# A change to a kernel

A Trainium2 kernel in Tile for eight cores. Each change is traced through the code before it is run; then its result is given, and at the end why.

## The inputs

From the reference program:

~~~python
D_MODEL = 1024
BATCH = 1
SEQ = 128
DEPTH = 2
DEC_BATCH = 1
DEC_SEQ = 512
PAST_LEN = 256
GRID_W = 64
MIX_WIDTH = D_MODEL
ATT_WIDTH = MIX_WIDTH // 2
CONV_WIDTH = MIX_WIDTH - ATT_WIDTH
N_ATT_HEADS = 4
V_HEAD_DIM = ATT_WIDTH // N_ATT_HEADS
QK_HEAD_DIM = V_HEAD_DIM // 2
N_CONV_GROUPS = 8
CONV_K = 3
ROPE_BASE = 10000.0
D_FF = 2816
N_EXPERTS = 8
TOP_K = 2
D_FF_EXPERT = 1408
N_DENSE = (DEPTH + 1) // 2
N_MOE = DEPTH // 2
N_MOD = 6
Q_BLOCK = 128
NORM_EPS = 1e-6
IN_COLS = 3 * ATT_WIDTH + 3 * CONV_WIDTH
kernel_name = 'hybrid_diffattn_shortconv_prefix_dit_step'
_drawn_inputs = setup_float32
def setup_float32(seed: int = 0) -> dict:
    key = jax.random.key(0)
    ks = jax.random.split(key, 21)
    f32 = jnp.float32
    def nrm(k, shape, s):
        return jax.random.normal(k, shape, f32) * s
    return {
        'x_prompt': nrm(ks[0], (BATCH, SEQ, D_MODEL), 1.0),
        'x_sample': nrm(ks[1], (DEC_BATCH, DEC_SEQ, D_MODEL), 1.0),
        'cache_k': nrm(ks[2], (DEC_BATCH, DEPTH, PAST_LEN, N_ATT_HEADS, 2, QK_HEAD_DIM), 1.0),
        'cache_v': nrm(ks[3], (DEC_BATCH, DEPTH, PAST_LEN, N_ATT_HEADS, V_HEAD_DIM), 1.0),
        'c': nrm(ks[4], (DEC_BATCH, D_MODEL), 1.0),
        'c_ctx': nrm(ks[5], (D_MODEL,), 1.0),
        'w_ada': nrm(ks[6], (DEPTH, D_MODEL, N_MOD * D_MODEL), 0.5 * D_MODEL ** -0.5),
        'b_ada': nrm(ks[7], (DEPTH, N_MOD * D_MODEL), 0.01),
        'norm_mix_g': 1.0 + nrm(ks[8], (DEPTH, D_MODEL), 0.02),
        'norm_ffn_g': 1.0 + nrm(ks[9], (DEPTH, D_MODEL), 0.02),
        'w_in': nrm(ks[10], (DEPTH, D_MODEL, IN_COLS), D_MODEL ** -0.5),
        'lambda_qk': nrm(ks[11], (DEPTH, 4, QK_HEAD_DIM), 0.1),
        'subln_g': 1.0 + nrm(ks[12], (DEPTH, V_HEAD_DIM), 0.02),
        'conv_w': nrm(ks[13], (DEPTH, CONV_K, CONV_WIDTH), CONV_K ** -0.5),
        'w_out': nrm(ks[14], (DEPTH, MIX_WIDTH, D_MODEL), MIX_WIDTH ** -0.5),
        'w_gu_dense': nrm(ks[15], (N_DENSE, D_MODEL, 2 * D_FF), D_MODEL ** -0.5),
        'w_down_dense': nrm(ks[16], (N_DENSE, D_FF, D_MODEL), D_FF ** -0.5),
        'w_router': nrm(ks[17], (N_MOE, D_MODEL, N_EXPERTS), D_MODEL ** -0.5),
        'w_gu_moe': nrm(ks[18], (N_MOE, N_EXPERTS, D_MODEL, 2 * D_FF_EXPERT), D_MODEL ** -0.5),
        'w_down_moe': nrm(ks[19], (N_MOE, N_EXPERTS, D_FF_EXPERT, D_MODEL), D_FF_EXPERT ** -0.5),
        'final_g': 1.0 + nrm(ks[20], (D_MODEL,), 0.02),
    }
def setup_float32(seed=0):
    import zlib
    import numpy as np
    out = dict(_drawn_inputs(seed))
    spreads = {}
    factors = {'norm_mix_g': 2.804,
     'norm_ffn_g': 3.576,
     'subln_g': 24.885,
     'final_g': 8.812,
     'cache_k': 8.0,
     'cache_v': 8.0}
    for name, (base, spread) in spreads.items():
        noise = np.random.default_rng([zlib.crc32(name.encode()), seed]).standard_normal(out[name].shape)
        drawn = base * np.exp(spread * noise) if base else spread * noise
        out[name] = __import__('jax').numpy.asarray(drawn.astype(out[name].dtype))
    for name, factor in factors.items():
        out[name] = (out[name] * factor).astype(out[name].dtype)
    return out
def setup_inputs():
    return {k: jnp.asarray(v).astype(jnp.bfloat16) for k, v in setup_float32(0).items()}
~~~

## The kernel

This version passes the check below. Parts that the changes do not touch are left out, as marked.

~~~python
import math
import numpy as np
import concourse.bass as bass
import concourse.tile as tile
from concourse import mybir
from concourse.libnrt import PhysicalAddress
from concourse.replica_groups import get_dma_mask_from_physical, logical_to_physical_core_id
AF = mybir.ActivationFunctionType
ALU = mybir.AluOpType
AX = mybir.AxisListType
BF = mybir.dt.bfloat16
F16 = mybir.dt.float16
F32 = mybir.dt.float32
I32 = mybir.dt.int32
GROUPS = [list(range(8))]
ALL = ("core_a", "core_b", "hbm")
EPS = 1e-6
CAP = 32
REST = 48
def input_shard_spec():
    return {
        "x_prompt": (None, ALL, None),
        "x_sample": (None, ALL, None),
        "c": (None, ALL),
        "c_ctx": (ALL,),
        "w_ada": (None, ALL, None),
        "w_down_dense": (None, ALL, None),
        "w_gu_moe": (None, ALL, None, None),
        "w_down_moe": (None, ALL, None, None),
    }
def _consts():
    c16 = np.zeros((128, 1024), np.float16)
    c16[:, 0:128] = np.eye(128)
    perm = np.zeros((128, 128))
    for base in (0, 32, 64, 96):
        for i in range(16):
            perm[base + 16 + i, base + i] = -1.0
            perm[base + i, base + 16 + i] = 1.0
    c16[:, 128:256] = perm
    tri = np.zeros((128, 128))
    for i in range(128):
        tri[i, i + 1:] = 1.0
    c16[:, 256:384] = tri
    c16[:, 384:640] = np.tile(np.arange(1, 33), 8)[None, :]
    c16[:, 640:1024] = np.tile(np.arange(33, 81), 8)[None, :]
    t = np.arange(512)
    freqs = (10000.0 ** (-np.arange(16, dtype=np.float64) / 16))
    row, col = t // 64, t % 64
    ang = np.zeros((64, 512))
    for d in range(64):
        ang[d] = (row if d < 32 else col) * freqs[d % 16]
    cs = np.zeros((128, 1024), np.float16)
    cs[0:64, 0:512] = np.cos(ang) * 0.125
    cs[64:128, 0:512] = np.cos(ang)
    cs[0:64, 512:1024] = np.sin(ang) * 0.125
    cs[64:128, 512:1024] = np.sin(ang)
    return c16, cs
def kernel(tc, ins, outs):
    from contextlib import ExitStack
    es = ExitStack()
    with es:
        es.enter_context(tc.manual_schedule())
        _body(tc, ins, outs, es, ExitStack)
def _body(tc, ins, outs, es, ExitStack):
    nc = tc.nc
    V, S, T = nc.vector, nc.scalar, nc.tensor
    y_p, y_s, new_k, new_v = outs
    c16_np, cs_np = _consts()
    c16_d = nc.inline_tensor(c16_np, name="c16")
    cs_d = nc.inline_tensor(cs_np, name="cs")
    arena = es.enter_context(tc.sbuf_pool(name="arena", bufs=1))
    st = es.enter_context(tc.sbuf_pool(name="st", bufs=1))
    wk = es.enter_context(tc.sbuf_pool(name="wk", bufs=2))
    early = ExitStack()
    wp = early.enter_context(tc.sbuf_pool(name="wp", bufs=1))
    mx = early.enter_context(tc.sbuf_pool(name="mx", bufs=1))
    big = es.enter_context(tc.psum_pool(name="big", bufs=2))
    sml = [es.enter_context(tc.psum_pool(name=f"sml{i}", bufs=1)) for i in range(4)]
    turn = [0]
    def pair(dt=F32, n=1024):
        return big.tile([128, n], dt, name="pair", tag="pair")
    def sbank(dt=F32, n=512, i=None):
        if i is None:
            i = turn[0] % 4
        turn[0] = i + 1
        return sml[i].tile([128, n], dt, name="sbank", tag="sbank")
    dma = nc.sync.dma_start
    SYNC = mybir.DependencyInfo(mybir.DependencyClass.Sync, mybir.DependencyReason.DATA)
    flight = []
    gates = []
    lim = [2.6]
    def load(out, in_, slow=False):
        d = dma(out=out, in_=in_)
        n = 2
        for s in out.shape:
            n *= s
        t = n / (180e3 if slow else 330e3)
        for g in gates:
            tc.add_manual_dep(d.ins, g.ins.name, SYNC, reason="paced load")
        gates.clear()
        acc = t
        for e, et in reversed(flight):
            acc += et
            if acc > lim[0]:
                tc.add_manual_dep(d.ins, e.ins.name, SYNC, reason="paced load")
                break
        flight.append((d, t))
        return d
    c16 = st.tile([128, 1024], F16, name="c16t")
    crow = wp.tile([2, 128], BF, name="crow")
    dma(out=crow[0:1, :], in_=ins["c_ctx"][:].unsqueeze(0))
    dma(out=crow[1:2, :], in_=ins["c"][:, :])
    ada = arena.tile([128, 2, 6144], BF, name="ada", offset=0)
    load(ada[:, 0, 0:2048], ins["w_ada"][0, :, 0:2048])
    xr = arena.tile([80, 1024], BF, name="xr", offset=61440)
    vrow = wp.tile([34, 128], BF, name="vrow")
    brow = wp.tile([96, 128], BF, name="brow")
    cs = wp.tile([128, 1024], F16, name="cst")
    S.preload_act_table_set("natural_log_exp_and_others")
    up = wp.tile([64, 2 + 128], F16, name="up")
    us = wp.tile([64, 2 + 512], F16, name="us")
    junk = st.tile([128, 512], F16, name="junk")
    nc.gpsimd.memset(up[:], 0.0)
    nc.gpsimd.memset(us[:], 0.0)
    nc.gpsimd.memset(junk[:], 0.0)
    gdma = nc.gpsimd.dma_start
    gdma(out=brow[:], in_=ins["b_ada"][:, :].rearrange("l (t p) -> (l t) p", p=128))
    gdma(out=vrow[0:16, :], in_=ins["norm_mix_g"][:, :].rearrange("l (t p) -> (l t) p", p=128))
    gdma(out=vrow[16:32, :], in_=ins["norm_ffn_g"][:, :].rearrange("l (t p) -> (l t) p", p=128))
    gdma(out=vrow[32:34, :], in_=ins["subln_g"][:, :])
    dma(out=c16[:, 0:128], in_=c16_d[:, 0:128])
    dma(out=xr[16:80, :], in_=ins["x_sample"][0])
    dma(out=xr[0:16, :], in_=ins["x_prompt"][0])
    dma(out=cs[:], in_=cs_d[:, :])
    pid = nc.sync.partition_id()
    hd = nc.sync.snap(pid // 2) if hasattr(nc.sync, "snap") else pid // 2
    win = [arena.tile([128, 8, 512], BF, name="win0", offset=24576), wp.tile([128, 8, 512], BF, name="win1")]
    ck = wp.tile([128, 2, 2, 64], BF, name="ck")
    cv = wp.tile([128, 2, 2, 128], BF, name="cv")
    def win_piece(l, j):
        src = ins["w_in"][l].rearrange("(k p) c -> p k c", p=128)
        if j < 6:
            o = (0, 512, 1024, 2048, 2560, 1536)[j]
            load(win[l][:, :, j * 64:(j + 1) * 64], src[:, :, bass.ds(pid * 64 + o, 64)], True)
        else:
            load(win[l][:, :, 384:512], src[:, :, bass.ds(hd * 128 + 1024, 128)], True)
    def load_ctx(l):
        load(ck[:, l], ins["cache_k"][0, l].rearrange("(t p) h s d -> p t (h s d)", p=128)[:, :, bass.ds(pid * 64, 64)], True)
        load(cv[:, l], ins["cache_v"][0, l].rearrange("(t p) h d -> p t (h d)", p=128)[:, :, bass.ds(hd * 128, 128)], True)
    cw_row = wp.tile([6, 64], BF, name="cw_row")
    dma(out=cw_row[:], in_=ins["conv_w"][:, :, :].rearrange("l j c -> (l j) c")[:, bass.ds(pid * 64, 64)])
    lq = wp.tile([128, 512], BF, name="lq")
    def loads_first(gate):
        lim[0] = 100.0
        gates.append(gate)
        win_piece(0, 0)
        gates.append(gate)
        win_piece(0, 1)
        gates.append(gate)
        load(ck[:, 0], ins["cache_k"][0, 0].rearrange("(t p) h s d -> p t (h s d)", p=128)[:, :, bass.ds(pid * 64, 64)], True)
        gates.append(gate)
        load(c16[:, 128:384], c16_d[:, 128:384])
        for j in (3, 4):
            gates.append(gate)
            win_piece(0, j)
    wr = st.tile([128, 8, 8], BF, name="wr")
    def loads_start(gate):
        lim[0] = 4.8
        gates.append(gate)
        win_piece(0, 6)
        win_piece(0, 5)
        load(cv[:, 0], ins["cache_v"][0, 0].rearrange("(t p) h d -> p t (h d)", p=128)[:, :, bass.ds(hd * 128, 128)], True)
        dma(out=lq[:], in_=ins["lambda_qk"][:, :, :].rearrange("l j d -> (l j d)").unsqueeze(0).to_broadcast([128, 512]))
        dma(out=c16[:, 384:1024], in_=c16_d[:, 384:1024])
        dma(out=wr[:], in_=ins["w_router"][0].rearrange("(k p) e -> p k e", p=128))
    wout = [arena.tile([128, 8, 1024], BF, name="wo0", offset=45056), wp.tile([128, 8, 1024], BF, name="wo1")]
    def load_wout(l):
        src = ins["w_out"][l].rearrange("(k p) c -> p k c", p=128)
        for q in (2, 3, 0, 1):
            load(wout[l][:, q * 2:q * 2 + 2, :], src[:, q * 2:q * 2 + 2, :])
    gu = wp.tile([128, 8, 704], BF, name="gu")
    wd = wp.tile([128, 3, 1024], BF, name="wd")
    def loads_mixer0(gate):
        gates.append(gate)
        for q in range(2):
            load(ada[:, 0, 2048 + q * 2048:4096 + q * 2048], ins["w_ada"][0, :, 2048 + q * 2048:4096 + q * 2048])
        load_wout(0)
        gsrc = ins["w_gu_dense"][0].rearrange("(k p) c -> p k c", p=128)
        load_gu(0, 2)
    def load_gu(q0, q1, gate=None):
        if gate:
            gates.append(gate)
        gsrc = ins["w_gu_dense"][0].rearrange("(k p) c -> p k c", p=128)
        for q in range(q0, q1):
            k = slice(q * 2, q * 2 + 2)
            load(gu[:, k, 0:352], gsrc[:, k, bass.ds(pid * 352, 352)])
            load(gu[:, k, 352:704], gsrc[:, k, bass.ds(pid * 352 + 2816, 352)])
    mg = []
    def loads_dense(gate):
        gates.append(gate)
        load(wd[:, 0:2, :], ins["w_down_dense"][0, 0:256, :].rearrange("(k p) c -> p k c", p=128))
        load(wd[0:96, 2, :], ins["w_down_dense"][0, 256:352, :])
        for q in range(3):
            load(ada[:, 1, q * 2048:2048 + q * 2048], ins["w_ada"][1, :, q * 2048:2048 + q * 2048])
        for j in (0, 1, 6, 3, 4, 5):
            win_piece(1, j)
        load_ctx(1)
        load_wout(1)
    def load_mg(k0, k1, gate):
        gates.append(gate)
        for k in range(k0, k1):
            t_ = arena.tile([128, 2816], BF, name=f"mg{k}", offset=k * 5632)
            load(t_[:, 0:1408], ins["w_gu_moe"][0, 0, k * 128:(k + 1) * 128, 0:1408])
            load(t_[:, 1408:2816], ins["w_gu_moe"][0, 0, k * 128:(k + 1) * 128, 1408:2816])
            mg.append(t_)
    mdh = []
    def load_md(gate):
        gates.append(gate)
        md = arena.tile([128, 11, 1024], BF, name="md", offset=45056)
        mdh.append(md)
        src = ins["w_down_moe"][0, 0].rearrange("(k p) c -> p k c", p=128)
        for a, b in ((0, 2), (2, 4), (4, 6), (6, 8), (8, 10), (10, 11)):
            load(md[:, a:b, :], src[:, a:b, :])
    id16 = c16[:, 0:128]
    perm16 = c16[:, 128:256]
    tri16 = c16[:, 256:384]
    idbf = st.tile([128, 128], BF, name="idbf")
    id2 = st.tile([2, 2], BF, name="id2")
# ... lines 229 to 232 left out
    ones_bf = st.tile([128, 128], BF, name="ones_bf")
    V.memset(ones_bf[:], 1.0)
    ones16 = st.tile([128, 128], F16, name="ones16")
    V.memset(ones16[:], 1.0)
    epst = st.tile([128, 1], F32, name="epst")
    V.memset(epst[:], EPS)
    id32 = st.tile([128, 128], F32, name="id32")
    def warm(n, two=False):
        ps = pair() if two else sbank()
        for _ in range(n):
            T.matmul(ps[:, 0:512], lhsT=junk[:, 0:128], rhs=junk[:], start=True, stop=True)
    ps = sbank(BF, 1024)
    T.transpose(ps[:, 0:2], crow[:], id2[:])
    cT = st.tile([128, 2], F32, name="cT")
    V.tensor_copy(out=cT[:], in_=ps[:, 0:2])
    sgm = st.tile([128, 2], F32, name="sgm")
    S.activation(out=sgm[:], in_=cT[:], func=AF.Exp, scale=-1.0)
    V.tensor_scalar(out=sgm[:], in0=sgm[:], scalar1=1.0, scalar2=None, op0=ALU.add)
    V.reciprocal(out=sgm[:], in_=sgm[:])
    sc16 = st.tile([128, 2], F16, name="sc16")
    V.tensor_tensor(out=sc16[:], in0=cT[:], in1=sgm[:], op=ALU.mult)
    V.tensor_copy(out=idbf[:], in_=id16)
    modp = wp.tile([128, 192], F32, name="modp")
    modg = [arena.tile([128, 8, 32], F32, name="modg0", offset=63488),
            wp.tile([128, 8, 64], F32, name="modg1"), wp.tile([128, 8, 96], F32, name="modg2")]
    mods = st.tile([128, 96, 2], F32, name="mods")
    MR = ((0, 16), (16, 48), (48, 96))
    def exchange(dsts, srcs, patterns, kind="repeat", outs_=None):
        with tc.collective(replica_groups=GROUPS, shared_outs=outs_ or dsts, sems=len(dsts)) as cc:
            incs = [cc.remote_dma_broadcast_einops(d, s, remote_sem=cc.sems[i], **{kind: p})
                    for i, (d, s, p) in enumerate(zip(dsts, srcs, patterns))]
            for i, d in enumerate(dsts):
                cc.wait_inc(cc.sems[i], incs[i], acquire=[d])
    def mod_mms(i):
        t0, t1 = MR[i]
        ps = pair() if i == 1 else sbank()
        for t in range(t0, t1):
            l, tt = t // 48, t % 48
            T.matmul(ps[:, 2 * t:2 * t + 2], lhsT=ada[:, l, tt * 128:(tt + 1) * 128], rhs=sc16[:], start=True, stop=True)
        return ps
    def mod_copy(i, ps):
        t0, t1 = MR[i]
        return V.tensor_copy(out=modp[:, 2 * t0:2 * t1], in_=ps[:, 2 * t0:2 * t1])
    def mod_part(i):
        d = mod_copy(i, mod_mms(i))
        mod_send(i)
        return d
    def mod_send(i, cc=None):
        t0, t1 = MR[i]
        if cc is None:
            exchange([modg[i][:]], [modp[:, 2 * t0:2 * t1]], ["R p f -> S p R f"])
        else:
            inc = cc.remote_dma_broadcast_einops(modg[i][:], modp[:, 2 * t0:2 * t1], remote_sem=cc.sems[2], repeat="R p f -> S p R f")
            cc.wait_inc(cc.sems[2], inc, acquire=[modg[i][:]])
    def mod_fin(i):
        t0, t1 = MR[i]
        n = t1 - t0
        V.tensor_reduce(out=mods[:, t0:t1, :].rearrange("p t c -> p (t c)"),
                        in_=modg[i][:].rearrange("p r f -> p f r"), axis=AX.X, op=ALU.add)
        V.tensor_tensor(out=mods[:, t0:t1, :], in0=mods[:, t0:t1, :],
                        in1=bT[:, t0:t1].unsqueeze(2).to_broadcast([128, n, 2]), op=ALU.add)
    loads_first(mod_part(0))
    xT = st.tile([128, 8, 80], F32, name="xT")
# ... lines 296 to 302 left out
    for q in range(2):
        sqt[q] = wk.tile([128, 320], BF, name="sq", tag=f"sq{q}")
        S.activation(out=sqt[q][:], in_=ps[:, q * 320:q * 320 + 320], func=AF.Square)
    S.activation(out=xT[:].rearrange("p k t -> p (k t)"), in_=ps[:, 0:640], func=AF.Copy)
    vT = st.tile([128, 34], F32, name="vT")
    V.tensor_copy(out=vT[:], in_=pb_[:, 0:34])
    bT = st.tile([128, 96], F32, name="bT")
    V.tensor_copy(out=bT[:], in_=pb_[:, 128:224])
    A = st.tile([128, 4, 8, 5], F32, name="A")
    m5 = st.tile([128, 8, 8, 5], F32, name="m5")
    def bc(ap, n):
        sh = list(ap.shape)
        return ap.to_broadcast(sh[:-1] + [n])
    def make_Ap(i, l, m, goff):
        P = nc.gpsimd
        src = mods[:, l * 48 + m * 8:l * 48 + m * 8 + 8, :]
        gv = vT[:, goff:goff + 8].unsqueeze(2)
        for a_, b_, c_ in ((0, 1, 0), (1, 5, 1)):
            P.tensor_scalar(out=A[:, i, :, a_:b_], in0=bc(src[:, :, c_:c_ + 1], b_ - a_), scalar1=1.0, scalar2=None, op0=ALU.add)
        P.tensor_tensor(out=A[:, i], in0=A[:, i], in1=bc(gv, 5), op=ALU.mult)
    def make_A(i, l, m, goff):
        src = mods[:, l * 48 + m * 8:l * 48 + m * 8 + 8, :]
        gv = vT[:, goff:goff + 8].unsqueeze(2)
        for a_, b_, c_ in ((0, 1, 0), (1, 5, 1)):
            V.scalar_tensor_tensor(out=A[:, i, :, a_:b_], in0=bc(src[:, :, c_:c_ + 1], b_ - a_), scalar=1.0, in1=bc(gv, b_ - a_), op0=ALU.add, op1=ALU.mult)
    def make_m5(i, l, m, E=None):
        src = mods[:, l * 48 + m * 8:l * 48 + m * 8 + 8, :]
        for a_, b_, c_ in ((0, 1, 0), (1, 5, 1)):
            (E or V).tensor_copy(out=m5[:, i, :, a_:b_], in_=bc(src[:, :, c_:c_ + 1], b_ - a_))
    def g5(ap):
        return ap.unsqueeze(3).to_broadcast([128, ap.shape[1], 5, 16])
    def t5(ap):
        return ap.rearrange("p k (g t) -> p k g t", g=5)
    def mod(l, m):
        return mods[:, l * 48 + m * 8:l * 48 + m * 8 + 8, :]
    CR = ((0, 16, 0), (16, 80, 1))
    def square_half(half):
        ms = slice(half * 4, half * 4 + 4)
        sq = wk.tile([128, 320], BF, name="sq", tag=f"sq{half}")
        S.activation(out=sq[:], in_=xT[:, ms, :].rearrange("p k t -> p (k t)"), func=AF.Square)
        sqt[half] = sq
    def rstd(parts, scale):
        ps = sbank()
        n = parts[0].shape[-1]
        for i, p in enumerate(parts):
            T.matmul(ps[:, 0:n], lhsT=ones_bf[:], rhs=p, start=(i == 0), stop=(i == len(parts) - 1))
        rs = wk.tile([128, 320], F32, name="rs", tag="rs")
        S.activation(out=rs[:, 0:n], in_=ps[:, 0:n], func=AF.Ln, scale=scale, bias=epst[:])
        S.activation(out=rs[:, 0:n], in_=rs[:, 0:n], func=AF.Exp, scale=-0.5)
        return rs
    def stat_parts():
        return [sqt[h][:, k * 80:(k + 1) * 80] for h in range(2) for k in range(4)]
    KP = (slice(0, 2), slice(2, 5), slice(5, 8))
    def norm_mod(i, B, after=None):
        xa = wk.tile([128, 8, 80], F32, name="xa", tag="xa")
        for ms in (KP if i == 0 else [slice(0, 8)]):
            V.tensor_tensor(out=t5(xa[:, ms]), in0=t5(xT[:, ms]), in1=g5(A[:, i, ms]), op=ALU.mult)
        rs = rstd(stat_parts(), 1.0 / 1024)
        h = wk.tile([128, 8, 80], F16, name="h", tag="h")
        last = None
        pieces = [(ms, V) for ms in KP] if i < 3 else [(slice(0, 3), V), (slice(3, 6), V), (slice(6, 8), nc.gpsimd)]
        for ms, E in pieces:
            n = ms.stop - ms.start
            E.tensor_tensor(out=xa[:, ms], in0=xa[:, ms], in1=rs[:, 0:80].unsqueeze(1).to_broadcast([128, n, 80]), op=ALU.mult)
            last = E.tensor_tensor(out=t5(h[:, ms]), in0=t5(xa[:, ms]), in1=g5(m5[:, B, ms]), op=ALU.add)
        if after:
            after(last)
        return h
    hA = st.tile([128, 5120], F16, name="hA")
    hsA = hA[:, 0:4096].rearrange("p (k f) -> p k f", k=8)
    hpA = hA[:, 4096:5120].rearrange("p (k f) -> p k f", k=8)
    def gather_h(h):
        hsv = hsA.rearrange("p k (r f) -> p k r f", r=8)
        hpv = hpA.rearrange("p k (r f) -> p k r f", r=8)
        pt = "R p k f -> S p k R f"
        exchange([hsv[:, k] for k in KP] + [hpv], [h[:, k, 16:80] for k in KP] + [h[:, :, 0:16]], [pt] * 4)
    def resid(half, mv, g):
        ms = slice(half * 4, half * 4 + 4)
        tm = wk.tile([128, 4, 80], F32, name="tm", tag="tm")
        V.tensor_tensor(out=t5(tm[:]), in0=t5(mv), in1=g5(m5[:, g, ms]), op=ALU.mult)
        eng = V if half else nc.gpsimd
        eng.tensor_tensor(out=xT[:, ms, :], in0=xT[:, ms, :], in1=tm[:], op=ALU.add)
    lam = st.tile([128, 2], F32, name="lam")
    gsub = st.tile([128, 2], F32, name="gsub")
    cwT = wp.tile([64, 6], F32, name="cwT")
    dg = wp.tile([64, 6, 64], F16, name="dg")
    kT = [wp.tile([64, 768], F16, name=f"kT{l}") for l in range(2)]
    LI = [0.8 - 0.6 * math.exp(-0.3 * l) for l in range(2)]
    def small_prep():
        ps = sbank(BF, 1024)
        T.transpose(ps[0:64, 512:518], cw_row[:], idbf[0:6, 0:6])
        for t in range(2):
            T.transpose(ps[0:64, t * 128:(t + 1) * 128], ck[:, 0, t, :], idbf[:])
        V.tensor_copy(out=kT[0][:, 0:256], in_=ps[0:64, 0:256])
        V.tensor_copy(out=cwT[:], in_=ps[0:64, 512:518])
        nc.gpsimd.tensor_copy(out=id32[:], in_=id16)
        for j in range(6):
            V.tensor_scalar(out=dg[:, j, :], in0=c16[0:64, 0:64], scalar1=cwT[:, j:j + 1], scalar2=None, op0=ALU.mult)
    def lam_prep():
        P = nc.gpsimd
        lt = wp.tile([128, 4, 64], F32, name="lt")
        lqv = lq[:].rearrange("p (a two d) -> p a two d", two=2, d=64)
        P.tensor_tensor(out=lt[:], in0=lqv[:, :, 0, :], in1=lqv[:, :, 1, :], op=ALU.mult)
        le = st.tile([128, 4], F32, name="le")
        n = 64
        while n > 1:
            n //= 2
            P.tensor_tensor(out=lt[:, :, 0:n], in0=lt[:, :, 0:n], in1=lt[:, :, n:2 * n], op=ALU.add)
        S.activation(out=le[:], in_=lt[:, :, 0], func=AF.Exp)
        for l in range(2):
            P.tensor_tensor(out=lam[:, l:l + 1], in0=le[:, 2 * l + 1:2 * l + 2], in1=le[:, 2 * l:2 * l + 1], op=ALU.subtract)
            P.tensor_scalar(out=lam[:, l:l + 1], in0=lam[:, l:l + 1], scalar1=LI[l], scalar2=None, op0=ALU.subtract)
            P.tensor_scalar(out=gsub[:, l:l + 1], in0=vT[:, 32 + l:33 + l], scalar1=1.0 - LI[l], scalar2=None, op0=ALU.mult)
    def prep_k1():
        ps = sbank(BF, 1024)
        for t in range(2):
            T.transpose(ps[0:64, t * 128:(t + 1) * 128], ck[:, 1, t, :], idbf[:])
        V.tensor_copy(out=kT[1][:, 0:256], in_=ps[0:64, 0:256])
    kvo = st.tile([128, 2, 192], BF, name="kvo")
    convr = wp.tile([64, 8, 80], F16, name="convr")
    attr = wp.tile([128, 8, 80], F16, name="attr")
    def norm_rows(pe, z, n):
        V.reciprocal(out=z[:], in_=z[:])
        V.tensor_scalar(out=pe[:, 0:n], in0=pe[:, 0:n], scalar1=z[:], scalar2=None, op0=ALU.mult)
    def rows_T(pe, n, i):
        pt = sbank(F16, 1024, i)
        for j in range(n // 128):
            T.transpose(pt[:, j * 128:(j + 1) * 128], pe[:, j * 128:(j + 1) * 128], id16)
        return pt
    def mixer(l, h, hook=None, hook2=None, pre=None, mid=None):
        gather_h(h)
        outs_ = [attr[:], convr[:]] + ([modg[1][:]] if mid else [])
        with tc.collective(replica_groups=GROUPS, shared_outs=outs_, sems=3) as cc:
            mixer_body(l, cc, hook, hook2, pre, mid)
    def mixer_body(l, cc, hook, hook2, pre, mid):
# ... lines 438 to 442 left out
        def proj(dst, c0, n, src, ks=range(8)):
            mms = [T.matmul(dst, lhsT=w[:, k, c0:c0 + n], rhs=src[:, k, :], start=(k == 0), stop=(k == 7)) for k in ks]
            return mms[0]
# ... lines 446 to 453 left out
        u1 = mx.tile([128, 512], F16, name="u1", tag="u1")
        u2 = mx.tile([128, 512], F16, name="u2", tag="u2")
# ... lines 456 to 460 left out
        def gxs(a_, b_):
            proj(gx[:], 192, 128, hsA, range(a_, b_))
# ... lines 463 to 470 left out
        qs = mx.tile([64, 512], F16, name="qs", tag="qs")
        qp = mx.tile([64, 128], F16, name="qp", tag="qp")
        kp = mx.tile([64, 128], F16, name="kp", tag="kp")
        v16 = mx.tile([128, 640], F16, name="v16", tag="v16")
        xs = mx.tile([64, 640], F16, name="xs", tag="xs")
        S.activation(out=kT[l][:, 256:512], in_=ro[0][64:128, 0:256], func=AF.Copy)
        S.activation(out=qs[:, 0:256], in_=ro[0][0:64, 0:256], func=AF.Copy)
        V.tensor_copy(out=kT[l][:, 512:768], in_=ro[1][64:128, 0:256])
        V.tensor_copy(out=qs[:, 256:512], in_=ro[1][0:64, 0:256])
        def score(t):
            s1 = pair()
            T.matmul(s1[:, 0:512], lhsT=qs[:, t * 128:(t + 1) * 128], rhs=kT[l][:, 0:512], start=True, stop=True)
            T.matmul(s1[:, 512:768], lhsT=qs[:, t * 128:(t + 1) * 128], rhs=kT[l][:, 512:768], start=True, stop=True)
            return s1
        PT = mx.tile([128, 6, 512], F16, name="PT", tag="PT")
        PTp = mx.tile([128, 128], F16, name="PTp", tag="PTp")
        def put(eng, pt, t):
            dst, src = PT[:, :, t * 128:(t + 1) * 128], pt[:, 0:768].rearrange("p (j q) -> p j q", q=128)
            if eng is S:
                S.activation(out=dst, in_=src, func=AF.Copy)
            else:
                V.tensor_copy(out=dst, in_=src)
        def row_max(sc, n):
            nm = wk.tile([128, 1], F32, name="nm", tag="nm", bufs=4)
            V.tensor_reduce(out=nm[:], in_=sc, axis=AX.X, op=ALU.max, negate=True)
            return nm
        def row_exp(sc, nm, n):
            pe = mx.tile([128, 768], F16, name="pe", tag="pe", bufs=4)
            z = wk.tile([128, 1], F32, name="z", tag="z", bufs=4)
            S.activation(out=pe[:, 0:n], in_=sc, func=AF.Exp, bias=nm[:], accum_out=z[:])
            return pe, z
        def vals(t):
            for k in range(8):
                T.matmul(vs_[:, t * 128:(t + 1) * 128], lhsT=hsA[:, k, t * 128:(t + 1) * 128], rhs=w[:, k, 384:512], start=(k == 0), stop=(k == 7))
        gg = mx.tile([64, 512], F16, name="gg", tag="gg")
# ... lines 506 to 514 left out
        gg = mx.tile([64, 512], F16, name="gg", tag="gg")
        gbs = mx.tile([64, 640], F16, name="gbs", tag="gbs")
        pe0, z0 = row_exp(s0[:, 0:768], nm0, 768)
        S.activation(out=xs[:, 0:512], in_=gx[64:128, :], func=AF.Copy)
# ... lines 519 to 521 left out
        S.activation(out=gg[:], in_=gx[0:64, :], func=AF.Copy)
        nc.gpsimd.tensor_tensor(out=us[:, 1:513], in0=gg[:], in1=xs[:, 0:512], op=ALU.mult)
        S.activation(out=qp[:], in_=pr[0:64, 0:128], func=AF.Copy, scale=0.125)
        S.activation(out=kp[:], in_=pr[64:128, 0:128], func=AF.Copy)
        nm2 = row_max(s2[:, 0:768], 768)
# ... lines 527 to 542 left out
        S.activation(out=xs[:, 512:640], in_=p2[64:128, 0:128], func=AF.Copy)
        S.activation(out=gbs[:, 512:640], in_=p2[0:64, 128:256], func=AF.Copy)
# ... lines 545 to 550 left out
        S.activation(out=v16[:, 0:512], in_=vs_[:], func=AF.Copy)
        norm_rows(pe3, z3, 768)
        norm_rows(pep, zp, 128)
        for k in range(8):
            T.matmul(pr[:, 128:256], lhsT=hpA[:, k, :], rhs=w[:, k, 384:512], start=(k == 0), stop=(k == 7))
        T.matmul(pr[:, 256:320], lhsT=kp[:], rhs=c16[0:64, 0:64], start=True, stop=True)
        if mid:
            mid[0](1)
# ... lines 559 to 562 left out
        S.activation(out=PTp[:], in_=ptp[:, 0:128], func=AF.Copy)
# ... lines 564 to 566 left out
        def pv(t):
            op = po[t // 2][:, (t % 2) * 128:(t % 2) * 128 + 128]
            for j in range(6):
                lhs = cv[:, l, j, :] if j < 2 else v16[:, (j - 2) * 128:(j - 1) * 128]
                T.matmul(op, lhsT=lhs, rhs=PT[:, j, t * 128:(t + 1) * 128], start=(j == 0), stop=(j == 5))
        ato = mx.tile([128, 8, 80], F16, name="ato", tag="ato")
# ... lines 573 to 575 left out
        S.activation(out=ato[:, 0:4, 16:80], in_=po[0][:, 0:256].rearrange("p (r f) -> p r f", r=4), func=AF.Copy)
        S.activation(out=ato[:, :, 0:16], func=AF.Copy, in_=po[0][:, 256:384].rearrange("p (r f) -> p r f", r=8))
# ... lines 578 to 583 left out
        cvo = mx.tile([64, 8, 80], F16, name="cvo", tag="cvo")
        o = mx.tile([128, 320], F32, name="o", tag="o")
        o16 = mx.tile([128, 320], F16, name="o16", tag="o16")
        conv2 = mx.tile([128, 4, 80], F16, name="conv2", tag="conv2")
        if True:
# ... lines 589 to 594 left out
            for q in range(2):
                oq = o[:, q * 160:(q + 1) * 160]
                od = V.scalar_tensor_tensor(out=oq.rearrange("p (h t) -> p h t", h=2), in0=attr[:, 4 * q + 1:4 * q + 4:2, :], scalar=lam[:, l:l + 1], in1=attr[:, 4 * q:4 * q + 3:2, :], op0=ALU.mult, op1=ALU.add)
                sq = wk.tile([128, 320], BF, name="sqo", tag=f"sq{q}")
                S.activation(out=sq[:, 0:160], in_=oq, func=AF.Square)
                sqs.append(sq)
            if mid:
# ... lines 602 to 635 left out
    send = st.tile([128, 8, 8, 80], F16, name="send")
    recv = hA[:].rearrange("p (r m f) -> p r m f", r=8, m=8)
    def reduce_x(after):
# ... lines 639 to 641 left out
        for i, q in enumerate(qs_):
            n = (q.stop - q.start) * 80
            ps = sbank()
            for r in range(8):
                T.matmul(ps[:, 0:n], lhsT=id16, rhs=recv[:, r, q, :].rearrange("p m f -> p (m f)"), start=(r == 0), stop=(r == 7))
            V.tensor_tensor(out=xT[:, q, :], in0=xT[:, q, :], in1=ps[:, 0:n].rearrange("p (m t) -> p m t", t=80), op=ALU.add)
            if i == 1:
                square_half(0)
            if i == 3:
                square_half(1)
    def dense(h, hook, hooks2):
# ... lines 653 to 655 left out
        act = wp.tile([128, 3, 640], F16, name="act")
        for j in range(3):
# ... lines 658 to 673 left out
            sg = wk.tile([128, 640], F16, name="sg", tag="sg")
# ... lines 675 to 680 left out
        for m in range(8):
            if m % 2:
                i_ = m // 2 % 2 * 2
                sp = [sbank(i=i_)[:, 0:512], sbank(i=i_ + 1)[:, 0:128]]
            else:
                sp = pair()
                sp = [sp[:, 0:512], sp[:, 512:640]]
            for q, (a, b) in enumerate(((0, 512), (512, 640))):
                for j in range(3):
                    n = 128 if j < 2 else 96
                    T.matmul(sp[q], lhsT=wd[0:n, j, m * 128:(m + 1) * 128], rhs=act[0:n, j, a:b], start=(j == 0), stop=(j == 2))
            sv, pv_ = (x.rearrange("p (r f) -> p r f", r=8) for x in sp)
            if m % 2 == 1:
                S.activation(out=send[:, :, m, 16:80], in_=sv, func=AF.Identity, scale=g[:, m, 1:2])
                S.activation(out=send[:, :, m, 0:16], in_=pv_, func=AF.Identity, scale=g[:, m, 0:1])
            else:
                V.tensor_scalar(out=send[:, :, m, 16:80], in0=sv, scalar1=g[:, m, 1:2], scalar2=None, op0=ALU.mult)
                V.tensor_scalar(out=send[:, :, m, 0:16], in0=pv_, scalar1=g[:, m, 0:1], scalar2=None, op0=ALU.mult)
                if m == 0:
                    hooks2[1]()
        reduce_x(hooks2[2])
    def moe(h):
        early.close()
        late = es.enter_context(tc.sbuf_pool(name="late", bufs=1, reuse_waits="tile"))
        cnts = []
        kvall = late.tile([128, 8, 384], BF, name="kvall")
        def tail_io(mm):
            exchange([kvall[:]], [kvo[:].rearrange("p l f -> p (l f)")], ["R p f -> S p R f"])
            for l in range(2):
                dma(out=new_k[0, l].rearrange("t h s d -> t (h s) d"), in_=kvall[:, :, l * 192 + 128:l * 192 + 192])
                dma(out=new_v[0, l], in_=kvall[:, 0::2, l * 192:l * 192 + 128])
        warm(7)
        xrow = late.tile([80, 1024], F32, name="xrow")
        grow = late.tile([80, 1024], F16, name="grow")
        yr = late.tile([80, 1024], BF, name="yr")
        yA = late.tile([80, 8, 1024], BF, name="yA")
        rsA = late.tile([80, 8], F32, name="rsA")
        fgr = late.tile([80, 1024], BF, name="fgr")
        gT = late.tile([128, 8, 80], F16, name="gT")
        for a_, b_, c_ in CR:
            nc.gpsimd.tensor_copy(out=gT[:, :, a_:b_], in_=bc(mod(1, 5)[:, :, c_:c_ + 1], b_ - a_))
        def to_rows(dst, src, dt, idn):
            ps = pair(dt, 1024 if dt is F32 else 2048)
            for k in range(8):
                T.transpose(ps[0:80, k * 128:(k + 1) * 128], src[:, k, :], idn)
            for q in range(2):
                S.activation(out=dst[:, q * 512:q * 512 + 512], in_=ps[0:80, q * 512:q * 512 + 512], func=AF.Copy)
        lp = sbank()
        rows = late.tile([80, 1024], F16, name="rows")
        rp = [sbank(F16, 1024), sbank(F16, 1024)]
        for k in (0, 1, 2, 6, 7, 3, 4, 5):
            T.matmul(lp[0:80, 0:8], lhsT=h[:, k, :], rhs=wr[:, k, :], start=(k == 0), stop=(k == 5))
            T.transpose(rp[k // 4][0:80, (k % 4) * 128:(k % 4) * 128 + 128], h[:, k, :], id16)
            if k in (2, 7):
                warm(1, True)
        for q in range(2):
            S.activation(out=rows[:, q * 512:q * 512 + 512], in_=rp[q][0:80, 0:512], func=AF.Copy)
        warm(2, True)
        lg = late.tile([80, 8], F32, name="lg")
        m8 = late.tile([80, 8], F32, name="m8")
        V.max(out=m8[:], in_=lp[0:80, 0:8])
        rt = late.tile([80, 8], F16, name="rt")
        V.tensor_scalar(out=rt[:], in0=lp[0:80, 0:8], scalar1=m8[:, 1:2], scalar2=None, op0=ALU.is_ge)
        pp = sbank()
        T.matmul(pp[0:80, 0:8], lhsT=tri16[0:80, 0:80], rhs=rt[:], start=True, stop=True)
        T.matmul(pp[:, 16:24], lhsT=ones16[0:80, :], rhs=rt[:], start=True, stop=True)
        warm(3, True)
        pos = late.tile([80, 8], F32, name="pos")
        V.scalar_tensor_tensor(out=pos[:], in0=pp[0:80, 0:8], scalar=1.0, in1=rt[:], op0=ALU.add, op1=ALU.mult)
        gates_ = late.tile([80, 8], F32, name="gates")
        cntm = late.tile([128, 8], F32, name="cntm")
        cnta = late.tile([128, 8, 8], F32, name="cnta")
        def gate_values():
            nm = late.tile([80, 1], F32, name="nm1")
            V.tensor_scalar(out=nm[:], in0=m8[:, 0:1], scalar1=-1.0, scalar2=None, op0=ALU.mult)
            ge = late.tile([80, 8], F32, name="ge")
            S.activation(out=ge[:], in_=lg[:], func=AF.Exp, bias=nm[:])
            V.tensor_tensor(out=ge[:], in0=ge[:], in1=rt[:], op=ALU.mult)
            gz = late.tile([80, 1], F32, name="gz")
            V.tensor_reduce(out=gz[:], in_=ge[:], axis=AX.X, op=ALU.add)
            V.reciprocal(out=gz[:], in_=gz[:])
            V.tensor_scalar(out=gates_[:], in0=ge[:], scalar1=gz[:], scalar2=None, op0=ALU.mult)
        def moe_pass(pool, base, cap, iota, first):
            n = cap * 8
            nt = n // 128
            per = 512 // n
            pos_ = pos
            sel = pool.tile([80, 8, cap], F16, name=f"sel{base}")
            V.tensor_tensor(out=sel[:], in0=iota.rearrange("p (e s) -> p e s", e=8), in1=pos_[:].unsqueeze(2).to_broadcast([80, 8, cap]), op=ALU.is_equal)
            if first:
                V.tensor_copy(out=cntm[:], in_=pp[:, 16:24])
                V.tensor_copy(out=lg[:], in_=lp[0:80, 0:8])
                XS = pool.tile([128, 8, 8, cap], F16, name="XS")
                XR = pool.tile([128, 8, 8, cap], F16, name="XR")
            else:
                XS = send[:].rearrange("p a b c -> p (a b c)")[:, 0:64 * cap].rearrange("p (k e s) -> p k e s", k=8, e=8)
                XR = hA[:, 0:64 * cap].rearrange("p (k e s) -> p k e s", k=8, e=8)
            for q in range(4):
                for i in range(2):
                    k = q * 2 + i
                    if per == 1 or i == 0:
                        xp = sbank()
                    o = 0 if per == 1 else i * n
                    mm = T.matmul(xp[:, o:o + n], lhsT=rows[:, k * 128:(k + 1) * 128], rhs=sel[:].rearrange("p e s -> p (e s)"), start=True, stop=True)
                    if per == 1:
                        V.tensor_copy(out=XS[:, k].rearrange("p e s -> p (e s)"), in_=xp[:, o:o + n])
                if per > 1:
                    dst = XS[:, q * 2:q * 2 + 2].rearrange("p k e s -> p (k e s)")
                    if q % 2:
                        S.activation(out=dst, in_=xp[:, 0:512], func=AF.Copy)
                    else:
                        V.tensor_copy(out=dst, in_=xp[:, 0:512])
            if first:
                with tc.collective(replica_groups=GROUPS, shared_outs=[XR[:], cnta[:]], sems=5) as cc:
                    inc = [cc.remote_dma_broadcast_einops(XR[:, 2 * q:2 * q + 2], XS[:, 2 * q:2 * q + 2], remote_sem=cc.sems[q], rearrange="R p k S f -> S p k R f") for q in range(4)]
                    ic = cc.remote_dma_broadcast_einops(cnta[:], cntm[:], remote_sem=cc.sems[4], repeat="R p f -> S p R f")
                    for q in range(4):
                        cc.wait_inc(cc.sems[q], inc[q], acquire=[XR[:, 2 * q:2 * q + 2]])
                    cc.wait_inc(cc.sems[4], ic, acquire=[cnta[:]])
                gate_values()
                cmx = late.tile([1, 1], F32, name="cmx")
                V.tensor_reduce(out=cmx[:], in_=cnta[0:1].rearrange("p r e -> p (r e)"), axis=AX.X, op=ALU.max)
                cnt = late.tile([1, 1], I32, name="cnt")
                V.tensor_copy(out=cnt[:], in_=cmx[:])
                to_rows(grow, gT, F16, id16)
                to_rows(xrow, xT, F32, id32[:])
                S.preload_act_table_set("silu_and_others")
                pb = late.tile([128, 1], F16, name="probe")
                dma(out=fgr[:], in_=ins["final_g"][:].unsqueeze(0).to_broadcast([80, 1024]))
                load_md(V.tensor_copy(out=pb[:], in_=XR[:, 7, 7, cap - 1:cap]))
                cnts.append(cnt)
            else:
                exchange([XR], [XS], ["R p k S f -> S p k R f"], kind="rearrange")
            selg = pool.tile([80, nt, 8, 16], F16, name=f"selg{base}")
            for i in range(nt):
                V.tensor_tensor(out=selg[:, i], in0=sel[:, :, i * 16:(i + 1) * 16], in1=gates_[:].unsqueeze(2).to_broadcast([80, 8, 16]), op=ALU.mult)
            ac = pool.tile([128, 11, n], F16, name=f"ac{base}")
            for j0 in range(0, 11, per):
                js = range(j0, min(j0 + per, 11))
                gp = [sbank(), sbank()]
                for hb, c0 in ((0, 0), (1, 1408)):
                    for j in js:
                        o = (j - j0) * n
                        for k in range(8):
                            mm = T.matmul(gp[hb][:, o:o + n], lhsT=mg[k][:, c0 + j * 128:c0 + (j + 1) * 128], rhs=XR[:, k].rearrange("p r (i s) -> p i r s", s=16), start=(k == 0), stop=(k == 7))
                if j0 == 0:
                    tp = sbank(F16, 1024)
                    for i in range(nt):
                        T.transpose(tp[:, i * 80:(i + 1) * 80], selg[:, i].rearrange("p e s -> p (e s)"), c16[0:80, 0:80])
                    G = pool.tile([128, nt, 80], F16, name=f"G{base}")
                    V.tensor_copy(out=G[:].rearrange("p i t -> p (i t)"), in_=tp[:, 0:nt * 80])
                    if first:
                        tail_io(mm)
                w_ = len(js) * n
                sg = wk.tile([128, 640], F16, name="sg", tag="sg")
                S.activation(out=sg[:, 0:w_], in_=gp[0][:, 0:w_], func=AF.Silu)
                V.tensor_tensor(out=ac[:, j0:j0 + len(js), :].rearrange("p j n -> p (j n)"), in0=gp[1][:, 0:w_], in1=sg[:, 0:w_], op=ALU.mult)
            S.preload_act_table_set("natural_log_exp_and_others")
            YS = pool.tile([128, nt, 1024], F16, name=f"YS{base}")
            YR = pool.tile([128, nt, 1024], F16, name=f"YR{base}")
            cols = (slice(0, 256), slice(256, 576), slice(576, 896), slice(896, 1024))
            ssq = pool.tile([80, 4], F32, name=f"ssq{base}")
            def down(q):
                c = cols[q]
                w_ = c.stop - c.start
                for i in range(nt):
                    yp = sbank()
                    o = 0
                    for j in range(11):
                        T.matmul(yp[:, o:o + w_], lhsT=ac[:, j, i * 128:(i + 1) * 128], rhs=mdh[0][:, j, c], start=(j == 0), stop=(j == 10))
                    if i % 2 == 0:
                        V.tensor_copy(out=YS[:, i, c], in_=yp[:, o:o + w_])
                    else:
                        S.activation(out=YS[:, i, c], in_=yp[:, o:o + w_], func=AF.Copy)
            def scatter(q):
                c = cols[q]
                w_ = c.stop - c.start
                po = sbank()
                for i in range(nt):
                    T.matmul(po[0:80, 0:w_], lhsT=G[:, i, :], rhs=YR[:, i, c], start=(i == 0), stop=(i == nt - 1))
                tm = late.tile([80, 320], F32, name="tmr", tag="tmr", bufs=2)
                V.tensor_tensor(out=tm[:, 0:w_], in0=po[0:80, 0:w_], in1=grow[:, c], op=ALU.mult)
                V.tensor_tensor(out=xrow[:, c], in0=xrow[:, c], in1=tm[:, 0:w_], op=ALU.add)
                S.activation(out=tm[:, 0:w_], in_=xrow[:, c], func=AF.Square, accum_out=ssq[:, q:q + 1])
                V.tensor_tensor(out=yr[:, c], in0=xrow[:, c], in1=fgr[:, c], op=ALU.mult)
            sm = pool.tile([80, 2], F32, name=f"sm{base}")
            rsv = sm[:, 1:2]
            with tc.collective(replica_groups=GROUPS, shared_outs=[YR[:], yA[:], rsA[:]], sems=9) as cc:
                def ysend(q):
                    c = cols[q]
                    inc = cc.remote_dma_broadcast_einops(YR[:, :, c], YS[:, :, c], remote_sem=cc.sems[q], rearrange="R (S p) i f -> S (R p) i f")
                    cc.wait_inc(cc.sems[q], inc, acquire=[YR[:, :, c]])
                def xsend(q):
                    c = cols[q]
                    inc = cc.remote_dma_broadcast_einops(yA[:, :, c], yr[:, c], remote_sem=cc.sems[4 + q], repeat="R p f -> S p R f")
                    cc.wait_inc(cc.sems[4 + q], inc, acquire=[yA[:, :, c]])
                down(0)
                ysend(0)
                down(1)
                ysend(1)
                scatter(0)
                xsend(0)
                down(2)
                ysend(2)
                scatter(1)
                down(3)
                ysend(3)
                xsend(1)
                scatter(2)
                xsend(2)
                scatter(3)
                xsend(3)
                V.tensor_reduce(out=sm[:, 0:1], in_=ssq[:], axis=AX.X, op=ALU.add)
                S.activation(out=rsv, in_=sm[:, 0:1], func=AF.Ln, scale=1.0 / 1024, bias=epst[0:80])
                S.activation(out=rsv, in_=rsv, func=AF.Exp, scale=-0.5)
                inc = cc.remote_dma_broadcast_einops(rsA[:].unsqueeze(2), rsv, remote_sem=cc.sems[8], repeat="R p f -> S p R f")
                cc.wait_inc(cc.sems[8], inc, acquire=[rsA[:]])
            for r in range(8):
                if r in (1, 5):
                    S.activation(out=yA[:, r], in_=yA[:, r], func=AF.Copy, scale=rsA[:, r:r + 1])
                else:
                    V.tensor_scalar(out=yA[:, r], in0=yA[:, r], scalar1=rsA[:, r:r + 1], scalar2=None, op0=ALU.mult)
            def ys(a_, b_):
                dma(out=y_s[0].rearrange("(r p) d -> p r d", p=64)[:, a_:b_], in_=yA[16:80, a_:b_])
            def yp_(a_, b_):
                dma(out=y_p[0].rearrange("(r p) d -> p r d", p=16)[:, a_:b_], in_=yA[0:16, a_:b_])
            ys(0, 1)
            ys(1, 3)
            ys(3, 5)
            yp_(0, 5)
            ys(5, 7)
            ys(7, 8)
            yp_(5, 8)
        moe_pass(late, 0, CAP, c16[0:80, 384:640], True)
        def rest():
            with tc.sbuf_pool(name="mc2", bufs=1) as mc2:
                S.preload_act_table_set("silu_and_others")
                moe_pass(mc2, CAP, REST, c16[0:80, 640:1024], False)
        return cnts[0], rest
    mod_fin(0)
    make_A(0, 0, 1, 0)
    make_m5(0, 0, 0)
    h = norm_mod(0, 0, loads_start)
    mps = []
    def mod_mm(part):
        if part == 0:
            mps.append(pair())
        for t in range(16 + 16 * part, 32 + 16 * part):
            T.matmul(mps[0][:, 2 * t:2 * t + 2], lhsT=ada[:, 0, t * 128:(t + 1) * 128], rhs=sc16[:], start=True, stop=True)
        if part:
            lam_prep()
    def mod_cp(cc):
        S.activation(out=modp[:, 2 * MR[1][0]:2 * MR[1][1]], in_=mps[0][:, 2 * MR[1][0]:2 * MR[1][1]], func=AF.Copy)
        mod_send(1, cc)
    def mod_mid2():
        mod_fin(1)
    def mod_mid3():
        make_m5(2, 0, 2)
        make_A(1, 0, 4, 16)
        make_m5(1, 0, 3)
    mixer(0, h, loads_mixer0, lambda d: load_gu(2, 4, d), small_prep, (mod_mm, mod_cp, mod_mid2, mod_mid3))
    h = norm_mod(1, 1)
    def after_gu():
        mod_part(2)
    def after_down0():
        mod_fin(2)
    def after_down1():
        P = nc.gpsimd
        make_Ap(2, 1, 1, 8)
        make_m5(4, 1, 0, P)
        make_m5(6, 1, 2, P)
        make_m5(5, 1, 3, P)
        make_Ap(3, 1, 4, 24)
    dense(h, loads_dense, (after_gu, after_down0, after_down1))
    h = norm_mod(2, 4)
    def mixer1_loads(mm):
        load_mg(0, 6, mm)
    mixer(1, h, mixer1_loads, lambda d: load_mg(6, 8, d), prep_k1)
    h = norm_mod(3, 5)
    cnt, rest = moe(h)
    n_e = nc.values_load(cnt[:], min_val=0, max_val=80)
    with tc.If(n_e > CAP):
        rest()
~~~

## The check

Each version is built for the chip and then run in the instruction-level simulator with its race detector on. The run must end, and the outputs must be finite and agree with the reference within bounds. A version can fail by a data race, a semaphore race, a deadlock, NaN or inf, wrong values, a read of memory that it has not written, or a refusal by the build. The simulator fills memory that was never written with NaN and refuses most reads of bytes that still belong to an earlier tile. Tile gives a tile its slot at its first write; tiles of one tag take their slots in the order in which the code first writes them, while other ready work may be reordered; a deadlock over slots is found when the kernel is built.

## Change 1, to the kernel above

~~~diff
--- before.py
+++ after.py
@@ -861,7 +861,7 @@
                 tm = late.tile([80, 320], F32, name="tmr", tag="tmr", bufs=2)
                 V.tensor_tensor(out=tm[:, 0:w_], in0=po[0:80, 0:w_], in1=grow[:, c], op=ALU.mult)
                 V.tensor_tensor(out=xrow[:, c], in0=xrow[:, c], in1=tm[:, 0:w_], op=ALU.add)
-                S.activation(out=tm[:, 0:w_], in_=xrow[:, c], func=AF.Square, accum_out=ssq[:, q:q + 1])
+                S.activation(out=tm[:, 0:w_], in_=xrow[:, c], func=AF.Square, scale=1.0 / 32, accum_out=ssq[:, q:q + 1])
                 V.tensor_tensor(out=yr[:, c], in0=xrow[:, c], in1=fgr[:, c], op=ALU.mult)
             sm = pool.tile([80, 2], F32, name=f"sm{base}")
             rsv = sm[:, 1:2]
@@ -891,8 +891,7 @@
                 scatter(3)
                 xsend(3)
                 V.tensor_reduce(out=sm[:, 0:1], in_=ssq[:], axis=AX.X, op=ALU.add)
-                S.activation(out=rsv, in_=sm[:, 0:1], func=AF.Ln, scale=1.0 / 1024, bias=epst[0:80])
-                S.activation(out=rsv, in_=rsv, func=AF.Exp, scale=-0.5)
+                nc.gpsimd.tensor_scalar(out=rsv, in0=sm[:, 0:1], scalar1=EPS, scalar2=-0.5, op0=ALU.add, op1=ALU.pow)
                 inc = cc.remote_dma_broadcast_einops(rsA[:].unsqueeze(2), rsv, remote_sem=cc.sems[8], repeat="R p f -> S p R f")
                 cc.wait_inc(cc.sems[8], inc, acquire=[rsA[:]])
             for r in range(8):
~~~

### Trace

1. The diff, hunk by hunk.
   - Hunk 1, in `scatter(q)`: the Square activation gains `scale=1.0 / 32`. It touches `tm` (tag `tmr`, bufs=2), `xrow[:, c]` and `ssq[:, q:q + 1]`.
   - Hunk 2, in the collective block: two ScalarE instructions (Ln with `scale=1.0 / 1024, bias=epst[0:80]`, then Exp with `scale=-0.5`) become one GpSimd `tensor_scalar` with add EPS and pow -0.5, from `sm[:, 0:1]` to `rsv = sm[:, 1:2]`, both [80, 1] F32 in SBUF.

2. Arithmetic of hunk 1. ACTIVATE computes func(scale * in + bias), so the scale is applied before the square: (x/32)^2 = x^2/1024. 1/32 is a power of two, so the product is exact apart from underflow. The accumulator output sums the function results along the free dimension, so `ssq[:, q]` holds the sum of x^2 over `cols[q]`, divided by 1024. The widths 256 + 320 + 320 + 128 total 1024, so the four columns together give the mean square.

3. Who else reads `ssq` or `tm`? `ssq` has one reader, the `tensor_reduce` into `sm[:, 0:1]`. The squared `tm` is not read afterwards; for the next q it is another slot of `tmr`. So the new scaling reaches only the statistic.

4. Arithmetic of hunk 2. Old: exp(-0.5 * ln(sum/1024 + 1e-6)). New: (mean + 1e-6)^(-0.5). op0 is applied first with scalar1, then op1 with scalar2, the order that `scalar1=1.0 ... op0=ALU.add` style calls and the two-op form in `scalar_tensor_tensor(... op0=ALU.add, op1=ALU.mult)` use. Operand order for pow: in0 result as base, -0.5 as exponent. The existing `op0=ALU.subtract` with `scalar1=LI[l]` in `lam_prep` likewise takes the tensor on the left. The base is at least 1e-6, positive, so no NaN arises. The factor 1024 is removed exactly once and added exactly once.

5. Is the operand legal on GpSimd? The engine cannot touch PSUM; `sm` comes from `pool`, which is `late` or `mc2`, both `sbuf_pool`. Shapes are [80, 1] to [80, 1], F32, start partition 0. Immediates are floats. `tensor_scalar` on GpSimd is already used in `make_Ap` and `lam_prep`. Does GpSimd have `ALU.pow`? The Trainium skill does not list the ALU operations of GpSimd; it describes its elementwise path as microcode computing in fp32, which leaves a power possible, though not shown. No printed line forbids it; this remains the main uncertainty.

6. Ordering. `sm[:, 0:1]` is written by VectorE and read by GpSimd; the dependency is through a tile, so Tile emits the semaphore. `rsv` is then read by the broadcast into `rsA`, another tile access that Tile tracks. Previously the producer was ScalarE, so a cross-engine wait existed there too. The two columns of `sm` are disjoint, and the instruction reads VectorE's bytes only, partition by partition.

7. Is GpSimd busy with something that waits on this result? Inside the collective block the printed lines issue `ysend` and `xsend` transfers, `cc.wait_inc` calls and this op. Could GpSimd's in-order queue hold a wait that needs the new op? The new op stands in program order after `xsend(3)` and before the `rsA` send, with `manual_schedule` in force. Earlier waits concern `cc.sems[0]` to `[7]`, whose senders do not depend on `rsv`. The `sems[8]` wait comes after it. So every core can reach the op before any core needs its `rsA` data: no cycle.

8. Removed instructions. Ln and Exp took waits on `sm` and `epst`. The later ScalarE work, `S.activation(out=yA[:, r], ... scale=rsA[:, r:r + 1])`, waits for `rsA` through the `acquire` of `sems[8]`, and for `yA` through `sems[4 + q]`. The wait for `yA` did not depend on Exp; the one for `rsA` did, through the send of `rsv`. `epst` keeps other readers in `rstd`. The preload `natural_log_exp_and_others` remains; Square and Copy are cheap fillers in every set, so no missing table function results.

9. The second pass, `rest()`, uses base 32 and its own `sm32` and `ssq32`. There `xrow` is updated further and squared again with the same scale, so it is equally consistent.

10. Weighing. Values agree in both hunks, ordering is carried by tile dependencies and the collective's acquires, and space is unchanged. The riskiest new access is the GpSimd pow on `sm`, closed by `sm = pool.tile([80, 2], F32, ...)` in SBUF and by the tracked write from `V.tensor_reduce`. A build refusal of pow on GpSimd is the residual risk. The forecast is a pass.

Verdict before the run: it passes the check (chance of passing: 83 in 100).

### Result

The version was refused by the build.

~~~text
AssertionError: tensor_scalar on nc.gpsimd: op0=add and op1=pow must each be one of bypass, add, subtract, mult, max, min, is_equal, is_gt, is_ge, is_le, is_lt, the Pool engine's TENSOR_SCALAR op set (neuron-cc: NCC_IXCG966 "Instruction engine check failed (Pool)"; a bit-vector op pair is a Vector-engine-only form there, NCC_IBIR766). not_equal and the bit-vector ops run on nc.vector.tensor_scalar; divide, pow, mod and abs_max on neither engine's tensor_scalar
~~~

## Why change 1 failed

Another version passed the same check. Against the failing version:

~~~diff
--- before.py
+++ after.py
@@ -41,8 +41,8 @@
     for i in range(128):
         tri[i, i + 1:] = 1.0
     c16[:, 256:384] = tri
-    c16[:, 384:640] = np.tile(np.arange(1, 33), 8)[None, :]
-    c16[:, 640:1024] = np.tile(np.arange(33, 81), 8)[None, :]
+    c16[:, 384:640] = np.tile(np.where(np.arange(1, 33) <= 16, np.arange(1, 33), 999), 8)[None, :]
+    c16[:, 640:1024] = np.tile(np.arange(17, 65), 8)[None, :]
     t = np.arange(512)
     freqs = (10000.0 ** (-np.arange(16, dtype=np.float64) / 16))
     row, col = t // 64, t % 64
@@ -861,7 +861,7 @@
                 tm = late.tile([80, 320], F32, name="tmr", tag="tmr", bufs=2)
                 V.tensor_tensor(out=tm[:, 0:w_], in0=po[0:80, 0:w_], in1=grow[:, c], op=ALU.mult)
                 V.tensor_tensor(out=xrow[:, c], in0=xrow[:, c], in1=tm[:, 0:w_], op=ALU.add)
-                S.activation(out=tm[:, 0:w_], in_=xrow[:, c], func=AF.Square, scale=1.0 / 32, accum_out=ssq[:, q:q + 1])
+                S.activation(out=tm[:, 0:w_], in_=xrow[:, c], func=AF.Square, accum_out=ssq[:, q:q + 1])
                 V.tensor_tensor(out=yr[:, c], in0=xrow[:, c], in1=fgr[:, c], op=ALU.mult)
             sm = pool.tile([80, 2], F32, name=f"sm{base}")
             rsv = sm[:, 1:2]
@@ -891,7 +891,8 @@
                 scatter(3)
                 xsend(3)
                 V.tensor_reduce(out=sm[:, 0:1], in_=ssq[:], axis=AX.X, op=ALU.add)
-                nc.gpsimd.tensor_scalar(out=rsv, in0=sm[:, 0:1], scalar1=EPS, scalar2=-0.5, op0=ALU.add, op1=ALU.pow)
+                S.activation(out=rsv, in_=sm[:, 0:1], func=AF.Ln, scale=1.0 / 1024, bias=epst[0:80])
+                S.activation(out=rsv, in_=rsv, func=AF.Exp, scale=-0.5)
                 inc = cc.remote_dma_broadcast_einops(rsA[:].unsqueeze(2), rsv, remote_sem=cc.sems[8], repeat="R p f -> S p R f")
                 cc.wait_inc(cc.sems[8], inc, acquire=[rsA[:]])
             for r in range(8):
@@ -958,5 +959,5 @@
     h = norm_mod(3, 5)
     cnt, rest = moe(h)
     n_e = nc.values_load(cnt[:], min_val=0, max_val=80)
-    with tc.If(n_e > CAP):
+    with tc.If(n_e > 16):
         rest()
~~~

The build stops at the line added by the second hunk of change 1: `nc.gpsimd.tensor_scalar(out=rsv, in0=sm[:, 0:1], scalar1=EPS, scalar2=-0.5, op0=ALU.add, op1=ALU.pow)`. The message states the rule that decides the case: on `nc.gpsimd`, both operations of a `tensor_scalar` must come from a fixed set that holds add, subtract, mult, max, min and comparisons. `op0=ALU.add` is in the set and `op1=ALU.pow` is not. The message adds that pow runs on neither engine's `tensor_scalar`, so naming `V` in place of `nc.gpsimd` would also be refused. Shapes, memory, values and semaphores play no part.

The passing version deletes that line and restores the ScalarE pair `func=AF.Ln, scale=1.0 / 1024, bias=epst[0:80]` and `func=AF.Exp, scale=-0.5`. It takes `scale=1.0 / 32` out of the Square as well, which keeps the factor 1/1024 applied once. This removes the illegal instruction itself, so it is a cure. The other differing lines, the two tables in `c16` and `tc.If(n_e > 16)`, lower the first pass's limit from 32 to 16 and have no bearing on the refused instruction. ScalarE is the engine that the Trainium skill's page on activation LUTs gives for exp, and that page names a table set that holds both exp and ln.

The refusal means that no program exists.

The trace in hindsight. Step 5 went wrong. It asked "Does GpSimd have `ALU.pow`?", found no page that lists the operations, and closed with "No printed line forbids it". It took microcode computing in fp32 as leaving a power possible, and the forecast of a pass rested on that. The printed code gave a warning, though no proof: each fully printed `tensor_scalar`, on either engine, uses add, subtract, mult or a comparison, and the same reciprocal square root is built in `rstd` from `AF.Ln` and `AF.Exp` on ScalarE. The Trainium skill's overview, in its engine table, sets GpSimd to cross-partition work and gives transcendentals to ScalarE. Step 10 named the right risk and then set it aside.

Step 7 is loose: it treats `cc.wait_inc` as waits placed before and after the new op. By default that call executes nothing and holds no engine; later accesses to the buffers in `acquire=` wait. Its conclusion of no cycle does not depend on this. Step 8 has no support for calling Square a filler of every table set, though the Square stood under the same preload before the change and nothing turned on it. The arithmetic of steps 2 and 4 stands, not run.

To carry over. When a change moves a computation to another engine or fuses it into a two-operation instruction, check each ALU operation against that engine's allowed set. An operation that no printed call on that instruction uses is an open risk, not a closed one.
